# A change to a kernel

A Trainium2 kernel in Tile for eight cores. Each change is traced through the code before it is run; then its result is given, and at the end why.

## The inputs

From the reference program:

~~~python
D_MODEL = 1024
BATCH = 1
SEQ = 512
DEPTH = 2
MIX_W = 768
XATT_HEADS = 4
XATT_DH = 64
XATT_W = XATT_HEADS * XATT_DH
MEM_LEN = 256
CONV_K = 3
ML_HEADS = 6
ML_DH = MIX_W // ML_HEADS
CHUNK = 128
D_IN_CONV = 3 * MIX_W + XATT_W
D_IN_MLSTM = 4 * MIX_W + 2 * ML_HEADS + XATT_W
N_CONV = (DEPTH + 1) // 2
N_MLSTM = DEPTH // 2
N_EXPERTS = 32
N_GROUPS = 8
EXPERTS_PER_GROUP = N_EXPERTS // N_GROUPS
TOP_K = 2
D_FF = 512
MOE_BLOCK = 128
ALPHA = (2.0 * DEPTH) ** 0.25
BETA = (8.0 * DEPTH) ** -0.25
LN_EPS = 1e-5
kernel_name = "hybrid_conv_mlstm_xattn_moe_deepnorm"
_drawn_inputs = setup_float32
def setup_float32(seed: int = 0) -> dict:
    key = jax.random.key(0)
    ks = jax.random.split(key, 20)
    f32 = jnp.float32
    nrm = lambda k, s, sc: jax.random.normal(k, s, f32) * sc
    gate_i = nrm(ks[5], (N_MLSTM, ML_HEADS), 0.1)
    gate_f = jax.random.uniform(ks[6], (N_MLSTM, ML_HEADS), f32, 3.0, 6.0)
    return {
        "x": nrm(ks[0], (BATCH, SEQ, D_MODEL), 1.0),
        "mem": nrm(ks[1], (BATCH, MEM_LEN, D_MODEL), 1.0),
        "conv_w_in": nrm(ks[2], (N_CONV, D_MODEL, D_IN_CONV), D_MODEL ** -0.5),
        "conv_w": nrm(ks[3], (N_CONV, CONV_K, MIX_W), CONV_K ** -0.5),
        "mlstm_w_in": nrm(ks[4], (N_MLSTM, D_MODEL, D_IN_MLSTM), D_MODEL ** -0.5),
        "mlstm_gate_b": jnp.concatenate([gate_i, gate_f], axis=-1),
        "mlstm_norm_g": 1.0 + nrm(ks[7], (N_MLSTM, MIX_W), 0.02),
        "w_kv_mem": nrm(ks[8], (DEPTH, D_MODEL, 2 * XATT_W), D_MODEL ** -0.5),
        "w_out": nrm(ks[9], (DEPTH, MIX_W + XATT_W, D_MODEL), (MIX_W + XATT_W) ** -0.5 * BETA),
        "ln1_g": 1.0 + nrm(ks[10], (DEPTH, D_MODEL), 0.02),
        "ln1_b": nrm(ks[11], (DEPTH, D_MODEL), 0.02),
        "ln2_g": 1.0 + nrm(ks[12], (DEPTH, D_MODEL), 0.02),
        "ln2_b": nrm(ks[13], (DEPTH, D_MODEL), 0.02),
        "router_w": nrm(ks[14], (D_MODEL, N_EXPERTS), D_MODEL ** -0.5),
        "router_b": nrm(ks[15], (N_EXPERTS,), 0.01),
        "w_gate": nrm(ks[16], (DEPTH, N_EXPERTS, D_MODEL, D_FF), D_MODEL ** -0.5),
        "w_up": nrm(ks[17], (DEPTH, N_EXPERTS, D_MODEL, D_FF), D_MODEL ** -0.5),
        "w_down": nrm(ks[18], (DEPTH, N_EXPERTS, D_FF, D_MODEL), D_FF ** -0.5 * BETA),
    }
def setup_float32(seed=0):
    import zlib
    import numpy as np
    out = dict(_drawn_inputs(seed))
    spreads = {}
    factors = {'mlstm_norm_g': 3.743}
    for name, (base, spread) in spreads.items():
        noise = np.random.default_rng([zlib.crc32(name.encode()), seed]).standard_normal(out[name].shape)
        drawn = base * np.exp(spread * noise) if base else spread * noise
        out[name] = __import__('jax').numpy.asarray(drawn.astype(out[name].dtype))
    for name, factor in factors.items():
        out[name] = (out[name] * factor).astype(out[name].dtype)
    return out
def setup_inputs():
    return {k: jnp.asarray(v).astype(jnp.bfloat16) for k, v in setup_float32(0).items()}
~~~

## The kernel

This version passes the check below. Parts that the changes do not touch are left out, as marked.

~~~python
from concourse import bass, mybir
BF = mybir.dt.bfloat16
F32 = mybir.dt.float32
U32 = mybir.dt.uint32
ALU = mybir.AluOpType
ACTF = mybir.ActivationFunctionType
AX = mybir.AxisListType
ALPHA = 4.0 ** 0.25
EPS = 1e-5
GROUPS = [list(range(8))]
NEG = -1e30
def input_shard_spec():
    e = ("core_a", "core_b", "hbm")
    return {
        "w_gate": (None, e, None, None),
        "w_up": (None, e, None, None),
        "w_down": (None, e, None, None),
    }
def kernel(tc, ins, outs):
    nc = tc.nc
    out = outs[0]
    pid = nc.partition_id()
    V, S, G, T, SP = nc.vector, nc.scalar, nc.gpsimd, nc.tensor, nc.sync
    import contextlib
    with contextlib.ExitStack() as st, nc.allow_non_contiguous_dma(reason="head and column slices"):
        const = st.enter_context(tc.sbuf_pool(name="const", bufs=1))
# ... lines 27 to 32 left out
        def mmps():
            return ps.tile([128, 512], F32, name="mm")
        xrow = act.tile([128, 4, 1024], BF, name="xrow", tag="xa8")
        xsrc = ins["x"][0].rearrange("(i p) d -> p i d", p=128)
        for i in range(4):
            (S if i % 2 else SP).dma_start(out=xrow[:, i], in_=xsrc[:, i])
        wc = act.tile([128, 8, 352], BF, name="wc", tag="wmix")
        cwi = ins["conv_w_in"][0]
        SP.dma_start(
            out=wc[:, :, 288:352],
            in_=cwi[:, bass.ds((pid // 2) * 64 + 2304, 64)].rearrange("(k p) f -> p k f", p=128),
        )
        wk = ins["w_kv_mem"]
        wkv0 = act.tile([128, 8, 96], BF, name="wkv0", tag="wif4")
        mrow = act.tile([128, 2, 1024], BF, name="mrow", tag="m4a")
        S.dma_start(out=mrow[:], in_=ins["mem"][0].rearrange("(i p) d -> p i d", p=128))
        SP.dma_start(out=wkv0[:, :, 0:64], in_=wk[0][:, bass.ds((pid // 2) * 64, 64)].rearrange("(k p) f -> p k f", p=128))
        SP.dma_start(out=wkv0[:, :, 64:96], in_=wk[0][:, bass.ds(pid * 32 + 256, 32)].rearrange("(k p) f -> p k f", p=128))
        for j in (1, 2, 0):
            SP.dma_start(
                out=wc[:, :, j * 96 : (j + 1) * 96],
                in_=cwi[:, bass.ds(pid * 96 + j * 768, 96)].rearrange("(k p) f -> p k f", p=128),
            )
        cwb = const.tile([96, 3], BF, name="cwb")
        SP.dma_start(out=cwb[:], in_=ins["conv_w"][0][:, bass.ds(pid * 96, 96)].rearrange("t p -> p t"))
        xz = const.tile([128, 512], BF, name="xz")
        for fh in range(2):
            SP.dma_start(out=xz[fh * 64 : fh * 64 + 64, :], in_=ins["x"][0][bass.ds(pid * 64, 64), fh * 512 : fh * 512 + 512])
        rwb = const.tile([128, 8, 32], BF, name="rwb")
        SP.dma_start(out=rwb[:], in_=ins["router_w"].rearrange("(k p) e -> p k e", p=128))
        rbb = const.tile([64, 32], BF, name="rbb")
        SP.dma_start(out=rbb[:], in_=ins["router_b"].rearrange("(o e) -> o e", o=1).to_broadcast([64, 32]))
        def ln_params(n, l, after=None):
            r = []
            for sfx in "gb":
                t = tmp.tile([128, 512], BF, name="ln" + sfx)
                for fh in range(2):
                    i = SP.dma_start(
                        out=t[fh * 64 : fh * 64 + 64, :],
                        in_=ins[n + sfx][l : l + 1, fh * 512 : fh * 512 + 512].to_broadcast([64, 512]),
                    )
                    if after is not None:
                        sync_dep(i, after, "behind the exchange")
                r.append(t)
            return r
        identf = const.tile([128, 128], F32, name="identf")
        G.memset(identf[:], 0.0)
        G.affine_select(out=identf[:], in_=identf[:], compare_op=ALU.not_equal, fill=1.0, base=0, pattern=[[-1, 128]], channel_multiplier=1)
        ident = const.tile([128, 128], BF, name="ident")
        V.tensor_copy(out=ident[:], in_=identf[:])
        ident2 = const.tile([128, 4, 64], BF, name="ident2")
        G.memset(ident2[:], 0.0)
        sumq = const.tile([128, 16], F32, name="sumq")
        V.tensor_reduce(out=sumq[:], in_=identf[:].rearrange("p (r q) -> p q r", r=8), axis=AX.X, op=ALU.add)
        for i in range(4):
            V.tensor_copy(out=ident2[:, i, 16 * i : 16 * i + 16], in_=sumq[:])
        ustrict = const.tile([128, 128], BF, name="ustrict")
        G.memset(ustrict[:], 1.0)
        G.affine_select(out=ustrict[:], in_=ustrict[:], compare_op=ALU.is_gt, fill=0.0, base=0, pattern=[[1, 128]], channel_multiplier=-1)
        onesb = const.tile([128, 128], BF, name="onesb")
        G.memset(onesb[:], 1.0)
        cmask = const.tile([128, 4, 128], BF, name="cmask")
        G.memset(cmask[:], 0.0)
        G.affine_select(out=cmask[:], in_=cmask[:], compare_op=ALU.is_ge, fill=-NEG, base=0, pattern=[[0, 4], [1, 128]], channel_multiplier=-1)
        iota = const.tile([128, 128], F32, name="iota")
        G.iota(iota[:], pattern=[[1, 128]], base=0, channel_multiplier=0, allow_small_or_imprecise_dtypes=True)
        swapf = const.tile([128, 128], F32, name="swapf")
        V.tensor_copy(out=swapf[:, 0:64], in_=identf[:, 64:128])
        V.tensor_copy(out=swapf[:, 64:128], in_=identf[:, 0:64])
        aident = const.tile([128, 128], F32, name="aident")
        V.tensor_scalar(out=aident[:], in0=identf[:], scalar1=ALPHA, scalar2=None, op0=ALU.mult)
        iotap = const.tile([128, 64], F32, name="iotap")
        G.iota(iotap[:], pattern=[[1, 64]], base=10000, channel_multiplier=0, allow_small_or_imprecise_dtypes=True)
        thr = const.tile([128, 8], F32, name="thr")
        G.iota(thr[:], pattern=[[64, 8]], base=64, channel_multiplier=0, allow_small_or_imprecise_dtypes=True)
        memx = const.tile([128, 28], BF, name="memx")
        G.memset(memx[:], 0.0)
        nsel = const.tile([128, 4, 128], F32, name="nsel")
        V.tensor_copy(out=nsel[:], in_=identf[:, 0:128:32].unsqueeze(2).to_broadcast([128, 4, 128]))
        su4 = const.tile([128, 128], F32, name="su4")
        G.memset(su4[:], 1.0)
        G.affine_select(out=su4[:], in_=su4[:], compare_op=ALU.is_ge, fill=0.0, base=-32, pattern=[[1, 128]], channel_multiplier=-1)
        rm = const.tile([128, 1], F32, name="rm")
        V.tensor_reduce(out=rm[:], in_=identf[:, 0:128:32], axis=AX.X, op=ALU.add)
        V.tensor_scalar(out=su4[:], in0=su4[:], scalar1=rm[:, 0:1], scalar2=None, op0=ALU.mult)
        negc = const.tile([128, 1], F32, name="negc")
        G.memset(negc[:], NEG)
        mhalf = const.tile([128, 4], F32, name="mhalf")
        G.memset(mhalf[:], -0.5)
        epsc = const.tile([128, 1], F32, name="epsc")
        G.memset(epsc[:], EPS)
        tset = const.tile([128, 1], F32, name="tset")
        S.activation(out=tset[:], in_=epsc[:], func=ACTF.Exp)
        one1 = const.tile([1, 1], F32, name="one1")
        G.memset(one1[:], 1.0)
        hist = []
        def sync_dep(inst, on, why):
            if isinstance(on, list):
                for o in on:
                    sync_dep(inst, o, why)
                return
            tc.add_manual_dep(
                inst.ins, on.ins.name,
                mybir.DependencyInfo(mybir.DependencyClass.Sync, mybir.DependencyReason.DATA),
                reason=why,
            )
        def after(inst, on):
            tc.add_manual_dep(
                inst.ins, on.ins.name,
                mybir.DependencyInfo(mybir.DependencyClass.NoSync, mybir.DependencyReason.DATA),
                reason="order",
            )
        def stream(pieces, after=None):
            for dst, src, *cond in pieces:
                i = SP.dma_start(out=dst, in_=src, cond=cond[0]) if cond else SP.dma_start(out=dst, in_=src)
                if len(hist) >= 3:
                    sync_dep(i, hist[-3], "at most three streamed loads in flight")
                if after is not None:
                    sync_dep(i, after, "behind the exchange")
                hist.append(i)
        def expert_pieces(l):
            res, pieces = {}, []
            for e0 in (0, 2):
                for e, i in ((e0, 0), (e0, 1), (e0 + 1, 0), (e0 + 1, 1), (e0, 2), (e0 + 1, 2)):
                    t = wpool.tile([128, 4, 1024] if i == 2 else [128, 8, 512], BF, name="wx")
                    res[e, i] = t
                    src = ins[("w_gate", "w_up", "w_down")[i]][l, e].rearrange("(k p) f -> p k f", p=128)
                    n = 2 if i == 2 else 4
                    for h in range(2):
                        pieces.append((t[:, n * h : n * h + n], src[:, n * h : n * h + n]))
            return res, pieces
        def wout_pieces(l):
            t = act.tile([128, 8, 1024], BF, name="wout")
            w = ins["w_out"][l]
            if l == 0:
# ... lines 168 to 171 left out
                ]
            else:
                src = w.rearrange("(r p) f -> p r f", p=128)
                p = [(t[:, 2 * i : 2 * i + 2], src[:, 2 * i : 2 * i + 2]) for i in range(4)]
            return t, p
        def transpose_block(dst, srcs, evac):
            p = pt.tile([128, 4, 128], BF, name="tr")
            for i, s in enumerate(srcs):
                T.transpose(p[:, i, :], s, ident[:])
            evac(out=dst, in_=p[:, 0 : len(srcs), :])
        def exchange(dst, src, stream=None, **kw):
            with tc.collective(replica_groups=GROUPS, shared_outs=[dst], sems=1, stream=stream) as cc:
                (recv,) = cc.sems
                inc = cc.remote_dma_broadcast_einops(dst, src, remote_sem=recv, **kw)
                cc.wait_inc(recv, inc, acquire=[dst])
                return cc.triggers[-1]
        def exchange2(dsts, srcs, **kw):
            with tc.collective(replica_groups=GROUPS, shared_outs=list(dsts), sems=2) as cc:
                incs = [cc.remote_dma_broadcast_einops(d, x, remote_sem=m, **kw) for d, x, m in zip(dsts, srcs, cc.sems)]
                for d, m, i in zip(dsts, cc.sems, incs):
                    cc.wait_inc(m, i, acquire=[d])
                return cc.triggers[-1]
        def warm(n, after):
            p, ms = mmps(), []
            for i in range(n):
                m = T.matmul(out=p[:], lhsT=ident[:], rhs=xz[:], start=True, stop=True, skip_group_check=True)
                if i == 0:
                    sync_dep(m, after, "not before the exchange")
                ms.append(m)
            return ms
        def layer_norm(z, g, b, name, first="b"):
            bs = tmp.tile([128, 6], F32, name="bs")
            V.bn_stats(out=bs[:], in_=z[:])
            sp = mmps()
            T.matmul(out=sp[:, 0:6], lhsT=identf[:], rhs=bs[:], start=True, stop=True)
            T.matmul(out=sp[:, 6:12], lhsT=swapf[:], rhs=bs[:], start=True, stop=True)
            mv = tmp.tile([128, 2], F32, name="mv")
            V.bn_aggr(out=mv[:], in_=sp[:, 0:12])
            ve = tmp.tile([128, 1], F32, name="ve")
            rs = tmp.tile([128, 1], F32, name="rs")
            if first == "f":
                V.tensor_scalar(out=ve[:], in0=mv[:, 1:2], scalar1=EPS, scalar2=None, op0=ALU.add)
                G.tensor_tensor(out=rs[:], in0=ve[:], in1=mhalf[:, 0:1], op=ALU.pow)
            else:
                S.activation(out=ve[:], in_=mv[:, 1:2], func=ACTF.Sqrt, bias=epsc[:, 0:1])
                V.reciprocal(out=rs[:], in_=ve[:])
            t1 = tmp.tile([128, 512], F32, name="t1", tag="f512")
            V.scalar_tensor_tensor(out=t1[:], in0=z[:], scalar=mv[:, 0:1], in1=g[:], op0=ALU.subtract, op1=ALU.mult)
            xb = act.tile([128, 512], BF, name="xb")
            xf = None if first == "only b" else act.tile([128, 512], F32, name=name + "f", tag="xres")
            def scaled(o, lo, hi):
                return V.scalar_tensor_tensor(out=o[:, lo:hi], in0=t1[:, lo:hi], scalar=rs[:, 0:1], in1=b[:, lo:hi], op0=ALU.mult, op1=ALU.add)
            if first == "f":
                for h in (0, 256):
                    scaled(xf, h, h + 256)
                done = S.copy(out=xb[:], in_=xf[:])
            elif first == "b":
                done = scaled(xb, 0, 512)
                scaled(xf, 0, 512)
            else:
                for h in (0, 256):
                    done = scaled(xb, h, h + 256)
            return xf, xb, done
        def resid(xf, after=None):
            z = pacc.tile([128, 512], F32, name="a0")
            m = T.matmul(out=z[:], lhsT=aident[:], rhs=xf[:], start=True, stop=False, skip_group_check=True)
            if after is not None:
                sync_dep(m, after, "in the shadow of the exchange")
            return z
        def softmax_pT(q, kT, base, pT, hd=0):
            for half in range(2):
# ... lines 243 to 246 left out
                mx = tmp.tile([128, 2], F32, name="mx")
                V.tensor_reduce(out=mx[:], in_=sc[:].rearrange("p (i m) -> p i m", i=2), axis=AX.X, op=ALU.max)
                nmx = tmp.tile([128, 2], F32, name="nmx")
                V.tensor_scalar(out=nmx[:], in0=mx[:], scalar1=-0.125, scalar2=None, op0=ALU.mult)
                sm = tmp.tile([128, 2], F32, name="sm")
                p = tmp.tile([128, 2, 256], BF, name="p")
                for i in range(2):
                    S.activation(out=p[:, i], in_=sc[:, i * 256 : i * 256 + 256], func=ACTF.Exp, bias=nmx[:, i : i + 1], scale=0.125, accum_out=sm[:, i : i + 1])
                rc = tmp.tile([128, 2], F32, name="rc")
                V.reciprocal(out=rc[:], in_=sm[:])
                for i in range(2):
                    V.tensor_scalar(out=p[:, i], in0=p[:, i], scalar1=rc[:, i : i + 1], scalar2=None, op0=ALU.mult)
                b = (hd * 2 + half) % 3
                tp = (pacc if b else pt).tile([128, 4, 128], BF, name=("tr", "a1", "a2")[b])
# ... lines 261 to 263 left out
                V.tensor_copy(out=pT[:, :, half * 256 : half * 256 + 256], in_=tp[:].rearrange("p (m i) t -> p m (i t)", m=2))
        def out_proj(z, hall, w):
            for r in range(8):
                for fh in range(2):
                    T.matmul(out=z[fh * 64 : fh * 64 + 64, :], lhsT=hall[:, r, :], rhs=w[:, r, fh * 512 : fh * 512 + 512], start=False, stop=(r == 7), skip_group_check=True)
        def router(x1f):
            x1T = tmp.tile([128, 4, 128], F32, name="x1T", tag="f512")
            p = mmps()
            for c in range(4):
                T.transpose(p[:, c * 128 : c * 128 + 128], x1f[:, c * 128 : c * 128 + 128], identf[:])
            S.copy(out=x1T[:, 0:2].rearrange("p c t -> p (c t)"), in_=p[:, 0:256])
            V.tensor_copy(out=x1T[:, 2:4].rearrange("p c t -> p (c t)"), in_=p[:, 256:512])
# ... lines 276 to 278 left out
            sc = tmp.tile([64, 32], F32, name="sc")
            lgdone = S.activation(out=sc[:], in_=lg[0:64, 0:32], func=ACTF.Sigmoid)
            sel = tmp.tile([64, 8, 2, 2], F32, name="sel")
            self_ = sel[:].rearrange("p g a b -> p (g a b)")
            V.tensor_tensor(out=self_, in0=sc[:], in1=rbf[:], op=ALU.add)
            M = tmp.tile([64, 8, 2], F32, name="M")
            A = tmp.tile([64, 8, 2], F32, name="A")
            V.tensor_tensor(out=M[:], in0=sel[:, :, :, 0], in1=sel[:, :, :, 1], op=ALU.max)
            V.tensor_tensor(out=A[:], in0=sel[:, :, :, 0], in1=sel[:, :, :, 1], op=ALU.add)
            gs = tmp.tile([64, 8], F32, name="gs")
            ga = tmp.tile([64, 8], F32, name="ga")
# ... lines 290 to 292 left out
            mx8 = tmp.tile([64, 8], F32, name="mx8")
            ix8 = tmp.tile([64, 8], U32, name="ix8")
            V.max(out=mx8[:], in_=gs[:])
            V.max_index(out=ix8[:], in_max=mx8[:], in_values=gs[:])
            pen = tmp.tile([64, 8], F32, name="pen")
            V.tensor_tensor(out=pen[:], in0=iota[0:64, 0:8], in1=ix8[:, 0:1].to_broadcast([64, 8]), op=ALU.not_equal)
            V.scalar_tensor_tensor(
                out=sel[:].rearrange("p g a b -> p g (a b)"), in0=pen[:].unsqueeze(2).to_broadcast([64, 8, 4]), scalar=NEG,
                in1=sel[:].rearrange("p g a b -> p g (a b)"), op0=ALU.mult, op1=ALU.add,
            )
            mx8b = tmp.tile([64, 8], F32, name="mx8b")
            ix8b = tmp.tile([64, 8], U32, name="ix8b")
            V.max(out=mx8b[:], in_=self_)
            V.max_index(out=ix8b[:], in_max=mx8b[:], in_values=self_)
            oh = tmp.tile([64, 2, 32], F32, name="oh")
            V.tensor_tensor(out=oh[:], in0=iota[0:64, 0:32].unsqueeze(1).to_broadcast([64, 2, 32]), in1=ix8b[:, 0:2].unsqueeze(2).to_broadcast([64, 2, 32]), op=ALU.is_equal)
            gn = act.tile([64, 8, 2, 4], F32, name="gn")
            gdone = V.tensor_tensor(
                out=gn[:].rearrange("p g c e -> p c g e"), in0=oh[:].rearrange("p c (g e) -> p c g e", g=8),
                in1=sc[:].rearrange("p (g e) -> p g e", g=8).unsqueeze(1).to_broadcast([64, 2, 8, 4]), op=ALU.mult,
            )
            return gn, gdone, lgdone
        def moe(l, x1f, x1b, xdone, wts, ln2, pieces):
            xall = act.tile([128, 8, 512], BF, name="xall", tag="xa8")
            exchange(xall[:], x1b[:], repeat="R (g q) f -> S (R q) g f", sizes={"q": 16})
            stream(pieces[0], xdone)
            gn, gdone, lgdone = router(x1f)
            gall = act.tile([128, 4, 8], F32, name="gall")
            exchange(gall[:], gn[:].rearrange("p g c e -> p (g c e)"), stream="gates", rearrange="R (s q) (S e) -> S (R q) s e", sizes={"q": 16, "S": 8})
            stream(pieces[1], gdone)
            z2 = resid(x1f, lgdone)
            warm(6, lgdone)
            g4 = act.tile([128, 4, 4], F32, name="g4")
            V.tensor_tensor(out=g4[:], in0=gall[:, :, 0:4], in1=gall[:, :, 4:8], op=ALU.add)
            memv = memx[:, 12:28].rearrange("p (s e) -> p s e", s=4)
            V.tensor_scalar(out=memv, in0=g4[:], scalar1=0.0, scalar2=None, op0=ALU.is_gt)
            rp = mmps()
            T.matmul(out=rp[:, 0:16], lhsT=ustrict[:], rhs=memx[:, 12:28], start=True, stop=False)
# ... lines 331 to 334 left out
            rk = act.tile([128, 16], F32, name="rk")
            V.scalar_tensor_tensor(out=rk[:], in0=memx[:, 12:28], scalar=1e4, in1=rp[:, 0:16], op0=ALU.mult, op1=ALU.add)
            msc = act.tile([128, 8, 512], BF, name="msc", tag="ms8")
            rkv = rk[:].rearrange("p (s e) -> p s e", s=4)
            ghl = act.tile([128, 4, 4, 2], BF, name="ghl")
            def gates_prep():
                gsum = act.tile([128, 4], F32, name="gsum")
                V.tensor_reduce(out=gsum[:], in_=g4[:], axis=AX.X, op=ALU.add)
                V.tensor_scalar(out=gsum[:], in0=gsum[:], scalar1=1e-37, scalar2=None, op0=ALU.max)
                V.reciprocal(out=gsum[:], in_=gsum[:])
                V.tensor_tensor(out=g4[:], in0=g4[:], in1=gsum[:].unsqueeze(2).to_broadcast([128, 4, 4]), op=ALU.mult)
                V.tensor_copy(out=ghl[:, :, :, 0], in_=g4[:])
                V.tensor_tensor(out=ghl[:, :, :, 1], in0=g4[:], in1=ghl[:, :, :, 0], op=ALU.subtract)
                cm = act.tile([128, 1], F32, name="cm")
                V.tensor_reduce(out=cm[:], in_=rp[:, 16:20], axis=AX.X, op=ALU.max)
                ov = act.tile([128, 8], F32, name="ov")
                V.tensor_scalar(out=ov[:], in0=thr[:], scalar1=cm[:, 0:1], scalar2=None, op0=ALU.is_lt)
                V.tensor_reduce(out=cm[:], in_=ov[:], axis=AX.X, op=ALU.add)
                nb = act.tile([128, 1], mybir.dt.int32, name="nb")
                V.tensor_copy(out=nb[:], in_=cm[:])
                return nb
            def block(wget, after_sel):
                sel = act.tile([128, 4, 4, 64], BF, name="selm", tag="pT")
                for s in range(4):
                    V.tensor_tensor(out=sel[:, s], in0=iotap[:].unsqueeze(1).to_broadcast([128, 4, 64]), in1=rkv[:, s].unsqueeze(2).to_broadcast([128, 4, 64]), op=ALU.is_equal)
                selv = sel[:].rearrange("p s e t -> p s (e t)")
                xg = act.tile([128, 8, 256], BF, name="xg", tag="xg")
                for j in range(4):
                    xp = mmps()
                    for i in range(2):
                        k = 2 * j + i
                        fh, c = divmod(k, 4)
                        for s in range(4):
                            T.matmul(out=xp[:, i * 256 : i * 256 + 256], lhsT=xall[:, fh * 4 + s, c * 128 : c * 128 + 128], rhs=selv[:, s], start=(s == 0), stop=(s == 3))
                    (V.tensor_copy if j % 2 else S.copy)(out=xg[:, 2 * j : 2 * j + 2].rearrange("p c t -> p (c t)"), in_=xp[:])
                nb = after_sel()
                gsl = act.tile([128, 2], F32, name="gsl")
                gp = mmps()
                for pr in range(2):
                    for a in range(2):
                        e = 2 * pr + a
                        for s in range(4):
                            T.matmul(out=gp[a * 64 : a * 64 + 64, pr * 2 : pr * 2 + 2], lhsT=sel[:, s, e], rhs=ghl[:, s, e], start=(s == 0), stop=(s == 3))
                V.tensor_reduce(out=gsl[:], in_=gp[:, 0:4].rearrange("p (r h) -> p r h", r=2), axis=AX.X, op=ALU.add)
                selT = act.tile([128, 2, 4, 128], BF, name="selT", tag="ut")
                for pr in range(2):
                    transpose_block(selT[:, pr], [selv[:, s, pr * 128 : pr * 128 + 128] for s in range(4)], V.tensor_copy)
                yb = act.tile([128, 2, 2, 512], BF, name="yb", tag="m4a")
                for pr in range(2):
                    hs = []
                    for a in range(2):
                        e = 2 * pr + a
                        gu = mmps()
                        for i in range(2):
                            w = wget(e, i)
                            for m in range(4):
                                for k in range(8):
                                    T.matmul(
                                        out=gu[:, i * 256 + m * 64 : i * 256 + m * 64 + 64], lhsT=w[:, k, m * 128 : m * 128 + 128],
                                        rhs=xg[:, k, e * 64 : e * 64 + 64], start=(k == 0), stop=(k == 7),
                                    )
                        sg = tmp.tile([128, 256], F32, name="sg")
                        S.activation(out=sg[:], in_=gu[:, 0:256], func=ACTF.Silu)
                        h = tmp.tile([128, 4, 64], BF, name="hb")
                        V.tensor_tensor(out=h[:].rearrange("p m t -> p (m t)"), in0=sg[:], in1=gu[:, 256:512], op=ALU.mult)
                        hs.append(h)
                    y = [pacc.tile([128, 512], F32, name="a1"), pacc.tile([128, 512], F32, name="a2")]
                    wd = [wget(2 * pr + a, 2) for a in range(2)]
                    for m in range(4):
                        for fh in range(2):
                            for a in range(2):
                                T.matmul(out=y[fh][a * 64 : a * 64 + 64, :], lhsT=hs[a][:, m], rhs=wd[a][:, m, fh * 512 : fh * 512 + 512], start=(m == 0), stop=(m == 3))
                    S.activation(out=yb[:, pr, 0], in_=y[0][:], func=ACTF.Copy, scale=gsl[:, pr : pr + 1])
                    V.tensor_scalar(out=yb[:, pr, 1], in0=y[1][:], scalar1=gsl[:, pr : pr + 1], scalar2=None, op0=ALU.mult)
                for fh in range(2):
                    for s in range(4):
                        mp = mmps()
                        for pr in range(2):
                            T.matmul(out=mp[:], lhsT=selT[:, pr, s], rhs=yb[:, pr, fh], start=(pr == 0), stop=(pr == 1))
                        mdone[s % 2] = (V.tensor_copy if s % 2 else S.copy)(out=msc[:, fh * 4 + s], in_=mp[:])
                return nb
            def more(e):
                sel = act.tile([128, 4, 64], BF, name="selm", tag="pT")
                V.tensor_tensor(out=sel[:], in0=iotap[:].unsqueeze(1).to_broadcast([128, 4, 64]), in1=rkv[:, :, 0:1].to_broadcast([128, 4, 64]), op=ALU.is_equal)
                xg = act.tile([128, 8, 64], BF, name="xg", tag="xg")
# ... lines 420 to 428 left out
                gsl = act.tile([128, 2], F32, name="gsl")
                V.tensor_reduce(out=gsl[0:64, 0:1], in_=gp[0:64, 0:2], axis=AX.X, op=ALU.add)
                selT = act.tile([128, 4, 128], BF, name="selT", tag="ut")
                tp = pt.tile([128, 4, 128], BF, name="tr")
# ... lines 433 to 435 left out
                def wget(i):
                    t = act.tile([128, 4, 1024] if i == 2 else [128, 8, 512], BF, name="wover", tag="xt8")
                    src = ins[("w_gate", "w_up", "w_down")[i]][l, bass.ds(e, 1)].rearrange("o (k p) f -> p (o k) f", p=128)
                    SP.dma_start(out=t[:], in_=src)
                    return t
                gu = []
                for i in range(2):
                    w = wget(i)
                    p = mmps()
                    for k in range(8):
                        T.matmul(out=p[0:64, :], lhsT=xg[:, k], rhs=w[:, k], start=(k == 0), stop=(k == 7))
                    gu.append(p)
                sg = tmp.tile([128, 512], F32, name="sg2", tag="f512")
                S.activation(out=sg[0:64], in_=gu[0][0:64, :], func=ACTF.Silu)
                h = act.tile([64, 512], BF, name="hov", tag="qT")
                V.tensor_tensor(out=h[:], in0=sg[0:64], in1=gu[1][0:64, :], op=ALU.mult)
                tp = pt.tile([128, 4, 128], BF, name="tr")
                for m in range(4):
                    T.transpose(tp[:, m, 0:64], h[:, m * 128 : m * 128 + 128], ident[0:64, 0:64])
                hT = act.tile([128, 4, 64], BF, name="hovT", tag="kTm")
                V.tensor_copy(out=hT[:], in_=tp[:, :, 0:64])
                w = wget(2)
                yb = act.tile([128, 2, 512], BF, name="yb", tag="m4a")
                for fh in range(2):
                    y = pacc.tile([128, 512], F32, name="a%d" % (fh + 1))
                    for m in range(4):
                        T.matmul(out=y[0:64, :], lhsT=hT[:, m], rhs=w[:, m, fh * 512 : fh * 512 + 512], start=(m == 0), stop=(m == 3))
                    V.tensor_scalar(out=yb[0:64, fh], in0=y[0:64, :], scalar1=gsl[0:64, 0:1], scalar2=None, op0=ALU.mult)
                for fh in range(2):
                    for s in range(4):
# ... lines 466 to 468 left out
                t = tmp.tile([128, 4, 4], F32, name="rkt")
# ... lines 470 to 472 left out
                t = tmp.tile([128, 4, 4, 2], BF, name="ght")
# ... lines 474 to 476 left out
            mdone = [None, None]
            nb = block(lambda e, i: wts[e, i], gates_prep)
            nbv = nc.values_load(nb[0:1, 0:1], min_val=0, max_val=7)
            with tc.If(nbv > 0, preferred_fallthrough_block=True):
                V.tensor_scalar(out=rk[:], in0=rk[:], scalar1=-64.0, scalar2=None, op0=ALU.add)
                with tc.For_i(0, nbv, 1):
                    with tc.For_i(0, 4, 1) as e:
                        more(e)
            S.preload_act_table_set("sqrt_and_others")
            mrec = act.tile([128, 2, 4, 512], BF, name="mrec", tag="xa8")
            exchange2(
                [mrec[:, 0], mrec[:, 1]], [msc[:, 0:4], msc[:, 4:8]],
                rearrange="R (S q) s f -> S (R q) s f", sizes={"q": 16},
            )
            warm(7, mdone)
            for fh in range(2):
                h = slice(fh * 64, fh * 64 + 64)
                for r in range(4):
                    T.matmul(out=z2[h], lhsT=ident2[:, r], rhs=mrec[:, fh, r], start=False, stop=(r == 3), skip_group_check=True)
            return mdone, layer_norm(z2, *ln2, "x2", "only b" if l else "b")
        xT = act.tile([128, 8, 512], BF, name="xT", tag="xt8")
        for i in range(4):
            for kh in range(2):
                b = 2 * i + kh
                tp = (pacc if b % 3 else pt).tile([128, 4, 128], BF, name=("tr", "a1", "a2")[b % 3])
                for k in range(4):
                    c = (kh * 4 + k) * 128
                    T.transpose(tp[:, k, :], xrow[:, i, c : c + 128], ident[:])
                (V.tensor_copy if b % 2 else S.copy)(out=xT[:, kh * 4 : kh * 4 + 4, i * 128 : i * 128 + 128], in_=tp[:])
        last = [None]
        def col_proj(wcols, m, rhs, p=None):
            p = mmps() if p is None else p
            for k in range(8):
                last[0] = T.matmul(out=p[0:m, :], lhsT=wcols(k), rhs=rhs(k), start=(k == 0), stop=(k == 7))
            return p
        x0 = lambda k: xT[:, k]
        hT = act.tile([128, 512], BF, name="hT")
        wout0, wo_p = wout_pieces(0)
        wts0, wx_p = expert_pieces(0)
        stream(wo_p + wx_p[:3])
        ln10 = ln_params("ln1_", 0)
        ln20 = ln_params("ln2_", 0)
        qp = col_proj(lambda k: wc[:, k, 288:352], 64, x0)
        q0 = act.tile([64, 512], BF, name="q0", tag="qT")
        qdone = S.copy(out=q0[:], in_=qp[0:64, :])
        memT = act.tile([128, 8, 256], BF, name="memT")
        for k in range(0, 8, 2):
            transpose_block(
                memT[:, k : k + 2].rearrange("p k (i t) -> p (k i) t", i=2),
                [mrow[:, i, kk * 128 : kk * 128 + 128] for kk in (k, k + 1) for i in range(2)],
                V.tensor_copy if k % 4 else S.copy,
            )
        def kv(wkv, kcols, vcols, name, after=None):
            kp = mmps()
            for k in range(8):
                m = T.matmul(out=kp[0:kcols, 0:256], lhsT=wkv[:, k, 0:kcols], rhs=memT[:, k], start=(k == 0), stop=(k == 7))
                if k == 0 and after is not None:
                    sync_dep(m, after, "in the shadow of the exchange")
            kT = act.tile([kcols, 256], BF, name="kT" + name)
            S.copy(out=kT[:], in_=kp[0:kcols, 0:256])
            v = act.tile([128, 2, vcols], BF, name="v" + name)
# ... lines 538 to 545 left out
        pT = act.tile([128, 2, 512], BF, name="pT", tag="pT")
        softmax_pT(q0, kT0, 0, pT)
        cwf = const.tile([96, 3], F32, name="cwf")
        c0 = V.tensor_copy(out=cwf[:], in_=cwb[:])
        sync_dep(c0, qdone, "loaded late")
        cgp = col_proj(lambda k: wc[:, k, 96:192], 96, x0)
        cgs = tmp.tile([96, 512], F32, name="cgs", tag="f512")
        S.copy(out=cgs[:], in_=cgp[0:96, :])
        xip = col_proj(lambda k: wc[:, k, 192:288], 96, x0)
        u = act.tile([96, 514], F32, name="u", tag="ut")
        V.memset(u[:, 0:2], 0.0)
        udone = V.tensor_tensor(out=u[:, 2:514], in0=cgs[:], in1=xip[0:96, :], op=ALU.mult)
        cv = tmp.tile([96, 512], F32, name="cv", tag="f512")
        V.tensor_scalar(out=cv[:], in0=u[:, 0:512], scalar1=cwf[:, 0:1], scalar2=None, op0=ALU.mult)
        V.scalar_tensor_tensor(out=cv[:], in0=u[:, 1:513], scalar=cwf[:, 1:2], in1=cv[:], op0=ALU.mult, op1=ALU.add)
        V.scalar_tensor_tensor(out=cv[:], in0=u[:, 2:514], scalar=cwf[:, 2:3], in1=cv[:], op0=ALU.mult, op1=ALU.add)
        bgp = col_proj(lambda k: wc[:, k, 0:96], 96, x0)
        hconv = V.tensor_tensor(out=hT[0:96, :], in0=cv[:], in1=bgp[0:96, :], op=ALU.mult)
# ... lines 564 to 567 left out
        rwf = const.tile([128, 8, 32], F32, name="rwf")
        late = []
        late += [V.tensor_copy(out=rwf[:], in_=rwb[:])]
        rbf = const.tile([64, 32], F32, name="rbf")
        late += [V.tensor_copy(out=rbf[:], in_=rbb[:])]
        xzf = act.tile([128, 512], F32, name="xzf", tag="xres")
# ... lines 574 to 577 left out
        hall = act.tile([128, 8, 64], BF, name="hall")
# ... lines 579 to 582 left out
        x1f, x1b, xdone = layer_norm(z, *ln10, "x1", "f")
        h6 = pid % 6
        mw = ins["mlstm_w_in"][0]
        wm = act.tile([128, 8, 512], BF, name="wm", tag="wmix")
        wkv1 = act.tile([128, 8, 256], BF, name="wkv1")
# ... lines 588 to 594 left out
        mdone, (x2f, x2b, xdone) = moe(0, x1f, x1b, xdone, wts0, ln20, (wx_p[7:8], wx_p[8:]))
        small = []
        wif = act.tile([128, 8, 2], BF, name="wif")
        for i in range(2):
            small.append(SP.dma_start(out=wif[:, :, i : i + 1], in_=mw[:, bass.ds(h6 + 3072 + 6 * i, 1)].rearrange("(k p) f -> p k f", p=128)))
        wif4 = act.tile([128, 8, 64], BF, name="wif4", tag="wif4")
        G.memset(wif4[:], 0.0)
        gbb = const.tile([128, 2], BF, name="gbb")
        for i in range(2):
            small.append(SP.dma_start(out=gbb[:, i : i + 1], in_=ins["mlstm_gate_b"][:, bass.ds(h6 + 6 * i, 1)].to_broadcast([128, 1])))
        gbf = const.tile([128, 2], F32, name="gbf")
        ngb = const.tile([128, 1], BF, name="ngb")
        small.append(SP.dma_start(out=ngb[:], in_=ins["mlstm_norm_g"][:, bass.ds(h6 * 128, 128)].rearrange("o d -> d o")))
        ngh = const.tile([128, 1], F32, name="ngh")
# ... lines 609 to 612 left out
        wts1, wx_p = expert_pieces(1)
        ln11 = ln_params("ln1_", 1, mdone)
        tdone = []
        x2T = act.tile([128, 4, 128], BF, name="x2T")
        transpose_block(x2T[:], [x2b[:, c * 128 : c * 128 + 128] for c in range(4)], lambda **kw: tdone.append(S.copy(**kw)))
        x2a = act.tile([128, 8, 512], BF, name="x2a", tag="xt8")
        exchange(x2a[:], x2T[:].rearrange("p c t -> p (c t)"), repeat="R p n -> S p R n")
        x2v = x2a[:].rearrange("p r (c f t) -> p r c f t", c=4, f=2)
        xr = lambda k: x2v[:, :, k % 4, k // 4, :]
        gcast = [
            V.tensor_copy(out=wif4[:, :, 0:1], in_=wif[:, :, 0:1]),
            V.tensor_copy(out=wif4[:, :, 32:33], in_=wif[:, :, 1:2]),
            V.tensor_copy(out=gbf[:], in_=gbb[:]),
            V.tensor_scalar(out=ngh[:], in0=ngb[:], scalar1=0.5, scalar2=None, op0=ALU.mult),
        ]
        for i in gcast:
            sync_dep(i, tdone, "in the shadow of the exchange")
        z = resid(x2f, tdone)
        warm(10, tdone)
        ln21 = ln_params("ln2_", 1, tdone)
        stream(wm_p[4:] + wm_p[3:4] + wo_p + wx_p[:6], tdone)
        hT1 = act.tile([128, 512], BF, name="hT")
        def mlstm():
# ... lines 636 to 644 left out
            rows = act.tile([128, 4, 128], F32, name="rows", tag="xg")
# ... lines 646 to 651 left out
            sm = pt.tile([128, 512], F32, name="tr")
            offm = T.matmul(out=sm[:, 0:1], lhsT=su4[:], rhs=rows[:, 2, 127:128], start=True, stop=True)
            off = tmp.tile([128, 1], F32, name="off")
# ... lines 655 to 657 left out
            ab = pacc.tile([128, 512], F32, name="a1")
            for i in range(4):
                T.matmul(out=ab[:, i * 128 : i * 128 + 128], lhsT=nsel[:, i], rhs=a, start=True, stop=True)
            r = act.tile([128, 512], F32, name="r", tag="ut")
# ... lines 662 to 664 left out
            acol = act.tile([128, 4], F32, name="acol")
            S.copy(out=acol[:], in_=sm[:, 128:256:32])
            wide = act.tile([128, 3, 512], F32, name="wide", tag="ms8")
            og, nrd, scr = (wide[:, i] for i in range(3))
            G.tensor_tensor(out=nrd, in0=r[:], in1=cmask[:].rearrange("p i t -> p (i t)"), op=ALU.add)
            qp = col_proj(lambda k: wm[:, k, 0:128], 128, xr, pacc.tile([128, 512], F32, name="a2"))
            qT = act.tile([128, 512], BF, name="qT", tag="qT")
            S.copy(out=qT[:], in_=qp[:])
            kp = col_proj(lambda k: wm[:, k, 128:256], 128, xr)
            kT = act.tile([128, 512], BF, name="kTm", tag="kTm")
            V.tensor_scalar(out=kT[:], in0=kp[:], scalar1=128.0 ** -0.5, scalar2=None, op0=ALU.mult)
            vp = mmps()
            def v_proj(lo, hi):
                for i in range(lo, hi):
                    for k in range(8):
                        for h in range(2):
                            T.matmul(
                                out=vp[h * 64 : h * 64 + 64, i * 128 : i * 128 + 128], lhsT=x2v[:, 2 * i + h, k % 4, k // 4, :],
                                rhs=wm[:, k, 256:384], start=(k == 0), stop=(k == 7), skip_group_check=True,
                            )
            v_proj(0, 2)
            gtile = act.tile([128, 4, 512], BF, name="gtile", tag="m4a")
            etile = act.tile([128, 4, 512], F32, name="etile", tag="xa8")
            gts = [gtile[:, i] for i in range(4)]
            for i in range(4):
                t0 = i * 128
                E = etile[:, i]
# ... lines 692 to 694 left out
                sp_ = mmps() if i < 3 else pacc.tile([128, 512], F32, name="a1")
                T.matmul(out=sp_[:, t0:512], lhsT=kT[:, t0 : t0 + 128], rhs=qT[:, t0:512], start=True, stop=True)
                glast = V.tensor_tensor(out=gts[i][:, t0:512], in0=E[:, t0:512], in1=sp_[:, t0:512], op=ALU.mult)
            va = act.tile([128, 4, 132], BF, name="va")
            G.memset(va[:, :, 128:129], 1.0)
            v_proj(2, 4)
            S.copy(out=va[:, :, 0:128], in_=vp[:].rearrange("p (i d) -> p i d", i=4))
            G.tensor_tensor(
                out=scr.rearrange("p (i t) -> p i t", i=4), in0=r[:].rearrange("p (i t) -> p i t", i=4),
                in1=identf[:].unsqueeze(1).to_broadcast([128, 4, 128]), op=ALU.mult,
            )
            em = act.tile([128, 4], F32, name="em")
# ... lines 707 to 711 left out
            hp = pacc.tile([128, 4, 128], F32, name="a2")
            for j in range(4):
# ... lines 714 to 716 left out
                for i in range(j + 1):
                    g = gts[i][:, j * 128 : j * 128 + 128]
                    hlast = T.matmul(out=dp[:, j : j + 1], lhsT=g, rhs=va[:, i, 128:129], start=(i == 0), stop=(i == j))
            ogp = col_proj(lambda k: wm[:, k, 384:512], 128, xr)
            S.activation(out=og, in_=ogp[:], func=ACTF.Tanh, scale=0.5)
            S.activation(out=og, in_=og, func=ACTF.Identity, scale=ngh[:, 0:1], bias=ngh[:, 0:1])
            bs = act.tile([128, 4, 6], F32, name="bs4")
            mv = act.tile([128, 4, 2], F32, name="mv4")
# ... lines 725 to 728 left out
            D = act.tile([128, 4], F32, name="rd4")
            V.scalar_tensor_tensor(out=D[:], in0=dp[:, 0:4], scalar=-1.0, in1=em[:], op0=ALU.mult, op1=ALU.max)
            V.tensor_tensor(out=D[:], in0=D[:], in1=dp[:, 0:4], op=ALU.max)
            V.scalar_tensor_tensor(out=D[:], in0=D[:], scalar=EPS, in1=D[:], op0=ALU.mult, op1=ALU.mult)
            vv = act.tile([128, 4], F32, name="vv4")
            V.tensor_tensor(out=vv[:], in0=mv[:, :, 1], in1=D[:], op=ALU.add)
            G.tensor_tensor(out=vv[:], in0=vv[:], in1=mhalf[:], op=ALU.pow)
            warm(6, hlast)
            hn = act.tile([128, 4, 128], BF, name="hn", tag="vT")
            dg = act.tile([128, 4, 128], BF, name="dg")
            tp = pt.tile([128, 512], F32, name="tr")
            for j in range(4):
                V.tensor_scalar(out=hn[:, j], in0=hp[:, j], scalar1=mv[:, j, 0:1], scalar2=None, op0=ALU.subtract)
            for j in range(4):
                V.tensor_scalar(out=dg[:, j], in0=ident[:], scalar1=vv[:, j : j + 1], scalar2=None, op0=ALU.mult)
                tlast = T.matmul(out=tp[:, j * 128 : j * 128 + 128], lhsT=hn[:, j], rhs=dg[:, j], start=True, stop=True)
            warm(3, tlast)
            for h in (0, 256):
                V.tensor_tensor(out=hT1[:, h : h + 256], in0=tp[:, h : h + 256], in1=og[:, h : h + 256], op=ALU.mult)
        def xattn():
            qp = col_proj(lambda k: wm[:, k, 0:128], 128, xr)
            q1 = act.tile([128, 512], BF, name="qT", tag="qT")
            S.copy(out=q1[:], in_=qp[:])
            kT1, v1 = kv(wkv1, 128, 128, "1")
            pTs = [act.tile([128, 2, 512], BF, name="pT", tag=t) for t in ("pT", "m4a")]
# ... lines 754 to 760 left out
                        start=(mt == 0), stop=(mt == 1), skip_group_check=True,
                    )
            S.copy(out=hT1[:], in_=op[:])
            warm(5, olast)
        with tc.If(pid < 6) as cmp:
            mlstm()
        with cmp.Else():
            xattn()
        hall1 = act.tile([128, 8, 64], BF, name="hall")
        hprobe = tmp.tile([128, 1], BF, name="hprobe")
        hdone = V.tensor_copy(out=hprobe[:], in_=hT1[:, 511:512])
        exchange(hall1[:], hT1[:], rearrange="R p (S t) -> S p R t", sizes={"S": 8})
        stream(wx_p[6:10], warm(6, hdone)[2])
        out_proj(z, hall1, wout1)
        x1f, x1b, xdone = layer_norm(z, *ln11, "x1", "f")
        _, (x2f, x2b, xdone) = moe(1, x1f, x1b, xdone, wts1, ln21, (wx_p[10:11], wx_p[11:]))
        fins = [act.tile([128, 8, 256], BF, name="fin%d" % h, tag=("xa8", "ms8")[h]) for h in range(2)]
        exchange2([f[:] for f in fins], [x2b[:, 0:256], x2b[:, 256:512]], repeat="R p f -> S p R f")
        ov = out[0].rearrange("(r j) f -> j r f", r=8)
        for h in range(2):
            for fh in range(2):
                c = fh * 512 + h * 256
                (SP if fh else S).dma_start(out=ov[:, :, c : c + 256], in_=fins[h][fh * 64 : fh * 64 + 64])
~~~

## The check

Each version is built for the chip and then run in the instruction-level simulator with its race detector on. The run must end, and the outputs must be finite and agree with the reference within bounds. A version can fail by a data race, a semaphore race, a deadlock, NaN or inf, wrong values, a read of memory that it has not written, or a refusal by the build. The simulator fills memory that was never written with NaN and refuses most reads of bytes that still belong to an earlier tile. Tile gives a tile its slot at its first write; tiles of one tag take their slots in the order in which the code first writes them, while other ready work may be reordered; a deadlock over slots is found when the kernel is built.

## Change 1, to the kernel above

~~~diff
--- before.py
+++ after.py
@@ -1,4 +1,6 @@
 from concourse import bass, mybir
+from concourse.libnrt import CoreAddress, get_dma_mask_from_physical
+from concourse.replica_groups import logical_to_physical_core_id
 BF = mybir.dt.bfloat16
 F32 = mybir.dt.float32
 U32 = mybir.dt.uint32
@@ -312,7 +314,7 @@
                 in1=sc[:].rearrange("p (g e) -> p g e", g=8).unsqueeze(1).to_broadcast([64, 2, 8, 4]), op=ALU.mult,
             )
             return gn, gdone, lgdone
-        def moe(l, x1f, x1b, xdone, wts, ln2, pieces):
+        def moe(l, x1f, x1b, xdone, wts, ln2, pieces, idle=None):
             xall = act.tile([128, 8, 512], BF, name="xall", tag="xa8")
             exchange(xall[:], x1b[:], repeat="R (g q) f -> S (R q) g f", sizes={"q": 16})
             stream(pieces[0], xdone)
@@ -353,6 +355,7 @@
                 nb = act.tile([128, 1], mybir.dt.int32, name="nb")
                 V.tensor_copy(out=nb[:], in_=cm[:])
                 return nb
+            hlast = [None]
             def block(wget, after_sel):
                 sel = act.tile([128, 4, 4, 64], BF, name="selm", tag="pT")
                 for s in range(4):
@@ -382,6 +385,8 @@
                 yb = act.tile([128, 2, 2, 512], BF, name="yb", tag="m4a")
                 for pr in range(2):
                     hs = []
+                    if pr and idle is not None:
+                        idle(hlast[0])
                     for a in range(2):
                         e = 2 * pr + a
                         gu = mmps()
@@ -396,7 +401,7 @@
                         sg = tmp.tile([128, 256], F32, name="sg")
                         S.activation(out=sg[:], in_=gu[:, 0:256], func=ACTF.Silu)
                         h = tmp.tile([128, 4, 64], BF, name="hb")
-                        V.tensor_tensor(out=h[:].rearrange("p m t -> p (m t)"), in0=sg[:], in1=gu[:, 256:512], op=ALU.mult)
+                        hlast[0] = V.tensor_tensor(out=h[:].rearrange("p m t -> p (m t)"), in0=sg[:], in1=gu[:, 256:512], op=ALU.mult)
                         hs.append(h)
                     y = [pacc.tile([128, 512], F32, name="a1"), pacc.tile([128, 512], F32, name="a2")]
                     wd = [wget(2 * pr + a, 2) for a in range(2)]
@@ -773,11 +778,27 @@
         stream(wx_p[6:10], warm(6, hdone)[2])
         out_proj(z, hall1, wout1)
         x1f, x1b, xdone = layer_norm(z, *ln11, "x1", "f")
-        _, (x2f, x2b, xdone) = moe(1, x1f, x1b, xdone, wts1, ln21, (wx_p[10:11], wx_p[11:]))
-        fins = [act.tile([128, 8, 256], BF, name="fin%d" % h, tag=("xa8", "ms8")[h]) for h in range(2)]
-        exchange2([f[:] for f in fins], [x2b[:, 0:256], x2b[:, 256:512]], repeat="R p f -> S p R f")
+        fins = act.tile([128, 2, 8, 256], BF, name="fins", tag="wmix")
+        def clear(dep):
+            sync_dep(V.memset(fins[:].rearrange("p h r f -> p (h r f)"), 0.0), dep, "while the engine is idle")
+        _, (x2f, x2b, xdone) = moe(1, x1f, x1b, xdone, wts1, ln21, (wx_p[10:11], wx_p[11:]), clear)
+        with tc.collective(replica_groups=GROUPS, shared_outs=[fins[:]], sems=2) as cc:
+            for arm in tc.SwitchCoreId([mybir.EngineType.Pool], n=128):
+                rank = arm.logical % 8
+                first = arm.logical - rank
+                place = [logical_to_physical_core_id(first + r, 0) for r in range(8)]
+                masks = [get_dma_mask_from_physical(p, place[0]) for p in place]
+                root = CoreAddress.from_physical(place[0])
+                for h in range(2):
+                    cc.remote_dma(
+                        fins[:, h, rank], x2b[:, h * 256 : h * 256 + 256], remote_sem=cc.sems[h],
+                        pid=root.pnc, routing_id=root.rid, dma_engine_mask=masks[rank],
+                    )
+                if rank == 0:
+                    for h in range(2):
+                        cc.wait_inc(cc.sems[h], sum(bin(m).count("1") for m in masks), acquire=[fins[:, h]])
         ov = out[0].rearrange("(r j) f -> j r f", r=8)
         for h in range(2):
             for fh in range(2):
                 c = fh * 512 + h * 256
-                (SP if fh else S).dma_start(out=ov[:, :, c : c + 256], in_=fins[h][fh * 64 : fh * 64 + 64])
+                (SP if fh else S).dma_start(out=ov[:, :, c : c + 256], in_=fins[fh * 64 : fh * 64 + 64, h])
~~~

### Trace

1. The diff, hunk by hunk.
 - Imports: `CoreAddress`, `get_dma_mask_from_physical` and `logical_to_physical_core_id`, used at build time only.
 - `moe` gains `idle=None`, and a one-element list `hlast` is made in `moe` before `block`.
 - `block` calls `idle(hlast[0])` before the `a` loop when `pr` is 1; the product into `hb` is stored in `hlast[0]`.
 - The tail: two `fin0`/`fin1` tiles (tags `xa8`, `ms8`) become one `fins` of `[128, 2, 8, 256]` under tag `wmix`, and `clear` memsets it.
 - `exchange2` becomes a collective with two semaphores. Its Pool switch sends each core's `x2b` halves to one root, and only the arm with `rank == 0` waits.
 - The output DMAs read `fins[fh * 64 : fh * 64 + 64, h]`.

2. Names and call order of `hlast`. `hlast = [None]` stands above `def block`, and `mlstm` has a local of that name in another function, so they do not collide. In layer 0 `idle` is None and nothing is added. In layer 1 `pr = 0` skips the call; `a = 0` and `a = 1` each store an instruction. At `pr = 1` the call passes the product of expert 1, never None. `sync_dep` takes `inst.ins` of a memset and `on.ins.name` of a `tensor_tensor`, the same kind of object as elsewhere.

3. Can the dependency of the memset close a cycle? The memset waits for the product of expert 1, an earlier instruction of the same Vector queue. That product needs `sg`, `gu`, `xg` and the weights, none of which needs `fins`. Later Vector work, such as the product of expert 2, may stand behind the memset but does not feed it. No cycle arises from this edge.

4. Slot of `fins`. Its size per partition is 2 * 8 * 256 * 2 = 8192 bytes. The tag `wmix` also holds `wc` (8 * 352 * 2 = 5632 bytes) and `wm` (8 * 512 * 2 = 8192 bytes). The maximum stays 8192, so no space is added. The order of first writes is `wc`, `wm`, then the memset of `fins`. The printed readers of `wm` are `col_proj` and `v_proj` in the two arms of `tc.If(pid < 6)`, and every later step depends on `hT1` from those arms. In the stream `wm_p[4:] + wm_p[3:4]`, `wm_p[3:4]` writes a part of `wm` before those reads. The release therefore does not depend on the memset or on anything after it. The overflow path `more` uses tags such as `pT`, `xg`, `ut`, `xt8`, `qT`, `kTm` and `m4a` in its printed lines, not `wmix`.

5. Is the memset legal and complete? `"p h r f -> p (h r f)"` is a contiguous `[128, 4096]` BF view in SBUF on Vector with value 0. It covers every byte the output DMAs later read: h 0 and 1, r 0 to 7, f 0 to 255, partitions 0 to 127. On a core that receives nothing, the reads thus find zeros, not unwritten memory. It runs before the `If` on `nbv` and before the last layer norm, and no other tile takes the slot afterwards.

6. Could a remote write land on the root before its memset? The case to rule out is sender 5 sending while the root is still in `block`. The collective declares `shared_outs=[fins[:]]`, and in Bass and Tile a collective has ready signals its peers wait for. The memset is a tracked write of `fins`, so the root's readiness for that buffer follows it. In addition, `x2b` on every core depends on the preceding `exchange2` over `mrec`, whose sends read `msc`. The root's `msc` is built from its `yb` in both halves, and the `pr = 1` part of that `yb` is written after the `pr = 1` products, which stand after the memset in the code. Every sender needs the root's share of `mrec` before it has `x2b`. Data thus supplies a second path, weaker because the scheduler may reorder the memset past ready Vector work. The line that closes the question is `shared_outs=[fins[:]]`.

7. Send addresses. For logical core 0: rank 0, first 0, destination `fins[:, 0, 0]` and `fins[:, 1, 0]` on `place[0]`. For core 5: rank 5, destination `fins[:, h, 5]`, the same root. For core 7: `fins[:, h, 7]`. For core 127 of 128 arms: rank 7, first 120, root logical 120. Source and destination are both `[128, 256]`, sources being columns 0 to 255 and 256 to 511 of `x2b`. Distinct ranks hit distinct 512-byte runs, so no two senders overlap.

8. The source. `x2b` is `xb` from `layer_norm(..., "only b")`, written by two `scaled` halves, 0 to 256 and 256 to 512. Each send reads one half; these are tracked operands. No later tile of `xb` is made after layer 1, so nothing overwrites it while a send is in flight.

9. Semaphore count. Each of eight senders issues one DMA per h on `cc.sems[h]`, limited to the engines of `masks[rank]`. The wait asks for the sum of the set bits of all eight masks. The Trainium skill's DMA page says each participating engine's last descriptor is a strongly ordered +1 after that engine's data. With one increment per masked engine, the sum is met only after the last engine of the last sender, rank 0's own send included. Two DMAs of one core use different semaphores, so h = 0 cannot fill h = 1. A partial sum never satisfies the wait. Whether `remote_dma` adds exactly one per masked engine lies in the builder, but mask and count come from the same `masks` list.

10. Does the wait hang, or is it missing where needed? It is issued after the rank 0 sends, in the same arm, so the root's own share is already issued. The other seven senders wait on nothing that the root produces after its wait. On ranks 1 to 7 no remote DMA targets their `fins` or semaphores, so no wait is missing there; their output reads follow only the memset.

11. Output read on the root. `acquire=[fins[:, h]]` for h = 0 and 1 covers all bytes, and the SP and S DMAs read `fins[fh*64 : fh*64+64, h]`, shape `[64, 8, 256]`, matching `ov[:, :, c : c + 256]`. For h = 1, fh = 1: c = 768, partitions 64 to 127, source columns 256 to 511 of `x2b`, which are features 768 to 1023. The arrangement equals the earlier `fins[h][p, R, f]`. The values on the root agree.

12. What do ranks 1 to 7 write? Their `fins` keeps the zeros, and the loop over `ov` is not guarded by rank, so their own `out` becomes zero. If the comparison takes every core's copy, that is wrong values; if it takes the first core's copy, the result is complete. `input_shard_spec` names only inputs and the printed check does not say which copy counts. The zero fill and the per-group root are consistent with one collected copy. This cannot be closed from the lines.

13. Removed code. `fin0` and `fin1` left tags `xa8` and `ms8`; no later tile takes the slots of `mrec` and `msc`. The waits of the final `exchange2` went with it, and step 10 accounts for them. PSUM is not touched by any hunk.

14. Weighing. No race, cycle, unwritten read or illegal operand was found. The riskiest new access is the remote write of `fins[:, h, rank]` on the root against the memset there, closed by `shared_outs=[fins[:]]`, with the read closed by the full-sum `wait_inc` and its `acquire`. What remains open is whether zeros in the outputs of the seven other cores are compared, which would be wrong values. The forecast is a pass, with F as the chief alternative.

Verdict before the run: it passes the check (chance of passing: 64 in 100).

### Result

The version passed the check.

## Why change 1 passed

A near version read memory that it had not written, or went out of bounds:

~~~text
concourse.bass_interp.WorkerFailure: Worker process crashed during simulation: 2 (exit code 1), 3 (exit code 1), 4 (exit code 1), 5 (exit code 1), 6 (exit code 1), 7 (exit code 1), 8 (exit code 1)
Worker 2 raised RuntimeError: Attempt to read data for sbuf tensor fin0_2551 (id: 278) accessed memory that's potentially conflicting with
- mrec_2512 (line 488, id: 271)
(The other workers' errors are in this exception's `raised`, and on stderr.)
~~~

From that version to this one (the hunks that bear on the fault; 4 others are left out):

~~~diff
--- before.py
+++ after.py
@@ -776,7 +779,9 @@
         out_proj(z, hall1, wout1)
         x1f, x1b, xdone = layer_norm(z, *ln11, "x1", "f")
-        _, (x2f, x2b, xdone) = moe(1, x1f, x1b, xdone, wts1, ln21, (wx_p[10:11], wx_p[11:]))
-        fins = [act.tile([128, 8, 256], BF, name="fin%d" % h, tag=("xa8", "ms8")[h]) for h in range(2)]
-        with tc.collective(replica_groups=GROUPS, shared_outs=[f[:] for f in fins], sems=2) as cc:
+        fins = act.tile([128, 2, 8, 256], BF, name="fins", tag="wmix")
+        def clear(dep):
+            sync_dep(V.memset(fins[:].rearrange("p h r f -> p (h r f)"), 0.0), dep, "while the engine is idle")
+        _, (x2f, x2b, xdone) = moe(1, x1f, x1b, xdone, wts1, ln21, (wx_p[10:11], wx_p[11:]), clear)
+        with tc.collective(replica_groups=GROUPS, shared_outs=[fins[:]], sems=2) as cc:
             for arm in tc.SwitchCoreId([mybir.EngineType.Pool], n=128):
                 rank = arm.logical % 8
@@ -787,13 +792,13 @@
                 for h in range(2):
                     cc.remote_dma(
-                        fins[h][:, rank], x2b[:, h * 256 : h * 256 + 256], remote_sem=cc.sems[h],
+                        fins[:, h, rank], x2b[:, h * 256 : h * 256 + 256], remote_sem=cc.sems[h],
                         pid=root.pnc, routing_id=root.rid, dma_engine_mask=masks[rank],
                     )
                 if rank == 0:
                     for h in range(2):
-                        cc.wait_inc(cc.sems[h], sum(bin(m).count("1") for m in masks), acquire=[fins[h][:]])
+                        cc.wait_inc(cc.sems[h], sum(bin(m).count("1") for m in masks), acquire=[fins[:, h]])
         ov = out[0].rearrange("(r j) f -> j r f", r=8)
         for h in range(2):
             for fh in range(2):
                 c = fh * 512 + h * 256
-                (SP if fh else S).dma_start(out=ov[:, :, c : c + 256], in_=fins[h][fh * 64 : fh * 64 + 64])
+                (SP if fh else S).dma_start(out=ov[:, :, c : c + 256], in_=fins[fh * 64 : fh * 64 + 64, h])
~~~

The easiest place to break was the read of the gathered result on the seven cores that receive nothing. Only the `rank == 0` arm announces a count with `acquire=[fins[:, h]]`, yet the loop over `ov` runs on every core, so on the other seven the output DMAs read whatever local bytes `fins` holds.

The line that keeps this right is `V.memset(fins[:].rearrange("p h r f -> p (h r f)"), 0.0)`. It writes all 8192 bytes per partition locally, after `wm`, the earlier holder of tag `wmix`, is finished.

The near version had no local write. Its `fins` were two tiles under tags `xa8` and `ms8`, where `mrec` and `msc` had lived, and only remote sends aimed at core 0 filled them. The message says so: seven workers crashed, and worker 2 reports a read of `fin0_2551` conflicting with `mrec_2512`, the earlier tile of `xa8`. Worker 1, likely the root, is the only one not listed.

The race detector reported no arrival that is unordered with the memset; the line taken to hold arrivals off is `shared_outs=[fins[:]]`. The count on the root covers all eight masks. The zeros on seven cores did not fail the comparison.

On a chip. No chip run of this version is shown, and a pass in the simulator leaves that open.

The trace in hindsight. The forecast was right. Step 5 decided it: on a core that receives nothing, the reads find zeros, "not unwritten memory".

Step 10 is loosely false: "The wait is issued after the rank 0 sends" treats it as an executed wait. By default `wait_inc` executes nothing; it binds this core's later accesses of `fins[:, h]`, and the kernel end. The no-hang conclusion stands. The same step's "their output reads follow only the memset" is false too: on ranks 1 to 7 those reads come after the join, so they wait for the largest count over the arms, and the join pads the other arms up to it. The padding brings no bytes, so the memset is still what those reads find.

Step 12's doubt, whether the seven zero outputs are compared, is settled by the pass: they do no harm to this check. Step 9 left the increment per masked engine to the builder; the pass is consistent with the announced sum.

Step 6 rested on the builder's ready signals, step 4 on the printed uses of `wmix` only.

To carry over. When an all-core exchange becomes a gather to one root, check that every core which receives nothing but still reads the receive buffer has written all of it locally; where that write runs on the root too, it belongs before the collective declares the buffer shared.
